# A change to a kernel

A Trainium2 kernel in raw Bass. Each change is traced through the code before it is run; then its result is given, and at the end why.

## The inputs

From the reference program:

~~~python
D_MODEL = 2048
BATCH = 1
SEQ = 512
DEPTH = 1
DEC_BATCH = 8
DEC_SEQ = 1
PAST_LEN = 2048
PAGE_SIZE = 128
HEAD_DIM = 64
D_RWKV = D_MODEL // 2
D_ATT = D_MODEL - D_RWKV
D_MIX = D_RWKV + D_ATT
N_RWKV_HEADS = D_RWKV // HEAD_DIM
N_ATT_HEADS = D_ATT // HEAD_DIM
LORA_W = 96
LORA_A = 96
SHIFT_W = 3 * D_RWKV + LORA_W + LORA_A
D_IN = SHIFT_W + D_RWKV + 4 * D_ATT
DIL_PATTERNS = ((128, 1), (512, 4), (2048, 16))
WIN_MAX = max(w for w, _ in DIL_PATTERNS)
BLK = 128
RMS_EPS = 1e-6
GN_EPS = 64e-5
L2_EPS = 1e-12
kernel_name = 'rwkv7_dilated_swa_parallel_heads_step'
_drawn_inputs = setup_inputs
def setup_inputs(seed: int = 0) -> dict:
    key = jax.random.key(seed)
    ks = jax.random.split(key, 24)
    f32 = jnp.float32
    buf = min(WIN_MAX, PAST_LEN)
    nrm = lambda k, shape, s: s * jax.random.normal(k, shape, f32)
    return {
        'x_prompt': nrm(ks[0], (BATCH, SEQ, D_MODEL), 1.0),
        'x_sample': nrm(ks[1], (DEC_BATCH, DEC_SEQ, D_MODEL), 1.0),
        'state_wkv': nrm(ks[2], (DEC_BATCH, N_RWKV_HEADS, HEAD_DIM, HEAD_DIM), 0.3),
        'state_shift': nrm(ks[3], (DEC_BATCH, SHIFT_W), 1.0),
        'cache_k_win': nrm(ks[4], (DEC_BATCH, buf, N_ATT_HEADS, HEAD_DIM), 1.0),
        'cache_v_win': nrm(ks[5], (DEC_BATCH, buf, N_ATT_HEADS, HEAD_DIM), 1.0),
        'norm_w': 1.0 + nrm(ks[6], (D_MODEL,), 0.05),
        'w_in': nrm(ks[7], (D_MODEL, D_IN), D_MODEL ** -0.5),
        'mu_shift': jax.random.uniform(ks[8], (SHIFT_W,), f32, 0.0, 1.0),
        'w0': jax.random.uniform(ks[9], (D_RWKV,), f32, -2.5, 0.5),
        'w_up': nrm(ks[10], (LORA_W, D_RWKV), 0.5 * LORA_W ** -0.5),
        'a0': nrm(ks[11], (D_RWKV,), 0.5),
        'a_up': nrm(ks[12], (LORA_A, D_RWKV), 0.5 * LORA_A ** -0.5),
        'k_k': 0.85 + nrm(ks[13], (D_RWKV,), 0.05),
        'k_a': 1.0 + nrm(ks[14], (D_RWKV,), 0.05),
        'r_k': nrm(ks[15], (N_RWKV_HEADS, HEAD_DIM), 0.1),
        'gn_w': 1.0 + nrm(ks[16], (D_RWKV,), 0.05),
        'gn_b': nrm(ks[17], (D_RWKV,), 0.05),
        'q_norm': 1.0 + nrm(ks[18], (HEAD_DIM,), 0.05),
        'k_norm': 1.0 + nrm(ks[19], (HEAD_DIM,), 0.05),
        'w_out': nrm(ks[20], (D_MIX, D_MODEL), D_MIX ** -0.5),
    }
def setup_inputs(seed=0):
    import zlib
    import numpy as np
    out = dict(_drawn_inputs(seed))
    spreads = {}
    factors = {'k_k': 3.301, 'gn_w': 2.974, 'gn_b': 3.022, 'q_norm': 8.0}
    for name, (base, spread) in spreads.items():
        noise = np.random.default_rng([zlib.crc32(name.encode()), seed]).standard_normal(out[name].shape)
        drawn = base * np.exp(spread * noise) if base else spread * noise
        out[name] = __import__('jax').numpy.asarray(drawn.astype(out[name].dtype))
    for name, factor in factors.items():
        out[name] = (out[name] * factor).astype(out[name].dtype)
    return out
~~~

## The kernel

This version passes the check below. Parts that the changes do not touch are left out, as marked.

~~~python
from contextlib import ExitStack
import numpy as np
import concourse.bass as bass
from concourse import mybir
from concourse.alu_op_type import AluOpType as ALU
ACT = mybir.ActivationFunctionType
F32 = mybir.dt.float32
F32R = mybir.dt.float32r
D = 2048
T = 512
NB = 8
TT = T + NB
HT = TT // 2
HD = 64
DR = D // 2
# ... lines 16 to 23 left out
C = 128
NC = T // C
MID = C // 2 - 1
LEVELS = 7
# ... lines 28 to 43 left out
def multiplicity(dist):
    dist = np.asarray(dist)
    ok = dist >= 0
    return ((ok & (dist <= 128)).astype(np.float32) + (ok & (dist % 4 == 0) & (dist <= 512))
            + (ok & (dist % 16 == 0) & (dist <= 2048))).astype(np.float32)
def constants():
    p = np.arange(128)[:, None]
    f = np.arange(128)[None, :]
    out = {}
    out["ident"] = (p == f)
# ... lines 54 to 63 stand in the diff
    out["place"] = p % 16 == np.arange(16)[None, :]
    out["gather"] = p // 16 == np.arange(NB)[None, :]
    ca = {k: np.ascontiguousarray(v, dtype=np.float32) for k, v in out.items()}
    slopes = 2.0 ** (-8.0 * np.arange(1, NH + 1) / NH)
    dist = (T - 128) + p - np.arange(T)[None, :]
    mult = multiplicity(dist)
# ... lines 70 to 79 left out
    at, n = {}, 0
    for k, v in table.items():
        at[k] = (n, n + v.shape[1])
        n += v.shape[1]
    return at, n
AT_A, NCA = layout(CONST_A)
AT_B, NCB = layout(CONST_B)
class Steps:
    def __init__(self, names, ahead=True):
        self.first = len(names) if ahead else 0
        self.names = names
        self.n = len(names)
        self.index = {k: j for j, k in enumerate(names)}
        assert len(self.index) == self.n
        self.turn = 0
    def at(self, i, name):
        return i * self.n + (self.first + self.index[name] + 1)
    def start(self, i):
        return i * self.n + self.first
    def one(self, name):
        assert self.names[self.turn % self.n] == name, (self.names[self.turn % self.n], name)
        self.turn += 1
        return 1
class Arena:
    def __init__(self, base, size):
        self.base, self.size, self.pos = base, size, 0
    def take(self, *shape):
        n = int(np.prod(shape))
        a = self.base[:, self.pos:self.pos + n]
        self.pos += n
        assert self.pos <= self.size, (self.pos, self.size)
        if len(shape) == 2:
            a = a.rearrange("p (a b) -> p a b", a=shape[0])
        elif len(shape) == 3:
            a = a.rearrange("p (a b c) -> p a b c", a=shape[0], b=shape[1])
        return a
# ... lines 116 to 123 stand in the diff
JS = [(h, b) for b in range(QB) for h in range(2)]
BEHIND_B = {"ssum": 6, "tokv": 2, "stok": 2, "qb": 14,
            **{f"s{b}": (4, 2, 2, 2)[b] for b in range(QB)},
# ... lines 127 to 135 left out
    out, at = {}, 0
# ... lines 137 to 140 left out
def build(nc, x_prompt, x_sample, state_wkv, state_shift, cache_k, cache_v, norm_w, w_in, mu_shift,
# ... lines 142 to 156 left out
    with ExitStack() as ctx:
# ... lines 158 to 166 left out
        CA = sb("CA", [128, NCA])
# ... lines 168 to 171 left out
        AREN = sb("AREN", [128, ARENA_N])
        ACC = [ctx.enter_context(nc.psum_tensor(f"acc{j}", [128, 2, 512], F32)) for j in range(2)]
        HB = ctx.enter_context(nc.psum_tensor("head_banks", [128, 4, 512], F32))
        ca = {k: CA[:, a:b] for k, (a, b) in AT_A.items()}
        ident, blk, blkmean = ca["ident"], ca["blk"], ca["blkmean"]
        def bc(a, n):
            return a.unsqueeze(1).to_broadcast([a.shape[0], n, a.shape[1]])
# ... lines 179 to 186 left out
        a_pe, a_act, a_dve, a_pool = sem("a_pe"), sem("a_act"), sem("a_dve"), sem("a_pool")
        b_pe, b_act, b_dve, b_pool = sem("b_pe"), sem("b_act"), sem("b_dve"), sem("b_pool")
        c_pe, c_act, c_dve, c_pool = sem("c_pe"), sem("c_act"), sem("c_dve"), sem("c_pool")
        s_passed = sem("waits_passed")
# ... lines 191 to 196 left out
        s_sst, o_sst = sem("sample_state_landed"), sem("sample_state_out")
# ... lines 198 to 222 left out
        GR = aa.take(NC, 8, C)
        NN = aa.take(2 * NC, C)
        RHS, U, S = aa.take(2, 128), aa.take(NC, 128), aa.take(NC, 128)
# ... lines 226 to 228 left out
        RV = aa.take(6, HD)
        V8, SA8, Y8 = aa.take(8), aa.take(8), aa.take(8)
        early = aa.pos
        SGW, KSQ, SSM, RN = aa.take(TT), aa.take(TT), aa.take(TT), aa.take(TT)
        LS, LC = aa.take(T), aa.take(NC, C + 1)
        E1, E2 = aa.take(NC, C + 1), aa.take(NC, C + 1)
# ... lines 235 to 243 stand in the diff
        Y, YC, YSQ = GBF[:, 0:TT], GBF[:, TT:2 * TT], GBF[:, 2 * TT:3 * TT]
        MIXO = BT
        lo = Arena(AREN, ARENA_N)
# ... lines 247 to 251 left out
        SL, SSL, QW = ba.take(2), ba.take(1), ba.take(2)
# ... lines 253 to 265 left out
        BTB = ba.take(2, T)
# ... lines 267 to 278 left out
        PE_P = Steps(["rows", "shift", *[f"x{k}" for k in range(KT)], "ltail"], ahead=False)
        ACT_P = Steps([*[f"{s}{t}" for t in (4, 0, 1, 2, 3) for s in ("sq", "ln", "rs")],
                       *[f"hi{k}" for k in range(KT)], "tanh", "ltail"], ahead=False)
        DVE_P = Steps(["zrow", "bias", "xn4", "xn0", "xn1", "xn2", "xn3", "rows", "shift",
                       *[f"lo{k}" for k in range(KT)],
# ... lines 284 to 308 stand in the diff
                        + [f"t{2 * b}", f"t{2 * b + 1}", f"o{b}"]]
        PE_B = Steps(["ssum", "tokk", "tokv", "stok", "qb", *seq, "sct", "pwt", "av", "avt"])
        ACT_B = Steps(["ln", "rn", "tokk", "tokv", "stok", "sgg", "ex0", "ex1",
                       *[x for j in range(nj) for x in [f"tp{j}"] + two_on("ex", j)], "sex", "pwc", "avc"])
        DVE_B = Steps(["kn", "qn", "sl", "gate",
# ... lines 314 to 316 left out
        POOL_B = Steps(["bt", "bts"])
# ... lines 318 to 330 left out
        def round_half(act, g, k, M=128):
# ... lines 332 to 334 left out
            act.activation(WH[:, k % 2, :, 0:M], WR[:, k % 4, :, 0:M], ACT.Copy).then_inc(s_hi, 1)
        def rest_half(pool, g, k, M=128):
# ... lines 337 to 340 left out
            pool.tensor_tensor(WL[:, k % 2, :, 0:M], WR[:, k % 4, :, 0:M],
                               WH[:, k % 2, :, 0:M].bitcast(F32), ALU.subtract).then_inc(s_lo, 1)
# ... lines 343 to 356 left out
        def evacuate(act, g, t, dst, M=128, at=None):
            act.wait_ge(s_half, g * 4 + (2 * t + 2 if at is None else at + 1))
            act.activation(dst, ACC[t % 2][0:M, :, 0:HT], ACT.Copy).then_inc(s_evac, 1)
# ... lines 360 to 364 left out
        def act_feed(act, span, g, name, dst, ahead=True):
# ... lines 366 to 374 left out
        def half_of(a, l, which):
            m = 2 ** l
# ... lines 377 to 385 stand in the diff
        block = ctx.enter_context(nc.Block())
        HBF = HB[:, :, :].rearrange("p a b -> p (a b)")
# ... lines 388 to 391 left out
        def w_half(off, i, k):
            cols = w_view[:, :, off:off + DR].rearrange("p t (i c) -> p t i c", i=PAIRS)
            return cols[:, 8 * (k % 2):8 * (k % 2) + 8, i, :]
        @block.sync
        def _(sp):
# ... lines 397 to 414 left out
            for s, n in ((o_tail, 32), (o_state, 32), (o_mix, 16), (o_sst, 16), (o_k, 16), (o_v, 16), (o_skv, 32),
                         (s_krow, 16), (s_vrow, 16), (c_dve, 2), (c_pe, 2), (o_y[0], 32), (o_y[1], 32)):
                sp.sem_inc(s, n)
# ... lines 418 to 422 left out
            def lora_up(i):
                if not isinstance(i, int) or i > 0:
                    sp.wait_ge(a_pe, PE_A.at(i - 1, "lora"))
# ... lines 426 to 434 left out
            def states_out(i):
                sp.wait_ge(a_dve, DVE_A.at(i, "ry"))
                sp.dma_start(half_t(wkv_s)[i], S1).then_inc(o_sst, 16)
# ... lines 438 to 455 left out
            def caches(i):
                if not isinstance(i, int) or i > 0:
                    sp.wait_ge(b_dve, DVE_B.at(i - 1, "pr2"))
                for n, (dst, view, s) in enumerate(((KC, kc_view, s_kc), (VC, vc_view, s_vc))):
                    if n == 1 and (not isinstance(i, int) or i > 0):
                        sp.wait_ge(b_pe, PE_B.at(i - 1, "av"))
                    cols = view.rearrange("s b (i c) -> s b i c", i=PAIRS)
                    sp.dma_start(dst[:, 0, :, :], cols[WIN - 128:WIN, :, i, :]).then_inc(s, 16)
                    sp.dma_start(dst[0:96, 1, :, :], cols[WIN - 512:WIN - 128:4, :, i, :]).then_inc(s, 16)
                    sp.dma_start(dst[0:96, 2, :, :], cols[0:WIN - 512:16, :, i, :]).then_inc(s, 16)
# ... lines 466 to 488 left out
            def x_again(m, t):
                cols = xp.rearrange("p t (m u c) -> p t m u c", u=2, c=128)
                scol = xs.rearrange("b (m u c) -> b m u c", u=2, c=128)
                sp.wait_ge(c_dve, done(0, m, 2))
                sp.dma_start(XR[:, t, :, :], cols[:, :, m, t, :]).then_inc(s_xr[t], 16)
# ... lines 494 to 496 left out
            for q, (a, b, pairs) in enumerate(((0, KT // 2, 0), (KT // 2, KT - 1, PAIRS - 1), (KT - 1, KT, PAIRS))):
                sp.wait_ge(o_mix, done(0, PAIRS + pairs, 16))
# ... lines 499 to 510 left out
        def _(pool):
            pool.sem_inc(a_pool, POOL_A.n)
            pool.sem_inc(b_pool, POOL_B.n)
# ... lines 514 to 517 left out
            def pair_a(i, g, ahead=True):
                def feed(name):
                    pool_feed(pool, span_a, g, name, ahead)
                pool.wait_ge(a_act, ACT_A.at(i, "sgg"))
# ... lines 522 to 542 stand in the diff
            pair_a(PAIRS - 1, group_b(0))
            def pair_b(i, g, ahead=True, fill=True):
                def feed(name):
                    if fill:
                        pool_feed(pool, span_b, g, name, ahead)
                feed("ssum")
                pool.wait_ge(b_dve, DVE_B.at(i, "sl"))
                pool.sem_inc(s_passed, 1)
                pool.wait_ge(s_cb, 16)
                for h in range(2):
                    bt = pool.tensor_scalar(BTB[:, h, :], cb["dist"], SL[:, h:h + 1], 1.0, ALU.mult, ALU.mult)
                bt.then_inc(b_pool, POOL_B.one("bt"))
# ... lines 555 to 562 left out
            for k in range(KT):
                pool.wait_ge(c_act, ACT_CP.at(0, f"hi{k}"))
                pool.tensor_tensor(XL[:, k, :], XL[:, k, :].bitcast(F32), XH[:, k, :].bitcast(F32),
                                   ALU.subtract).then_inc(c_pool, 1)
# ... lines 567 to 572 left out
        def _(pe):
            pe.sem_inc(a_pe, PE_A.n)
            pe.sem_inc(b_pe, PE_B.n)
            pe.wait_ge(s_const, 16)
            pe.wait_ge(s_rows, 16 * N_ROWS)
            pe.transpose(HB[:, 0, 0:ROWS], ROWT[0:ROWS, :], ident[0:ROWS, 0:ROWS]).then_inc(p_pe, PE_P.one("rows"))
# ... lines 579 to 612 left out
            def pair_a(i, g):
                def fill(name):
                    pe_fill(pe, span_a, g, name)
                def step(mm, name):
# ... lines 617 to 624 left out
                mm.then_inc(a_pe, PE_A.one("lora"))
# ... lines 626 to 629 left out
                mm.then_inc(a_pe, PE_A.one("kk"))
# ... lines 631 to 633 left out
                mm.then_inc(a_pe, PE_A.one("tail"))
                fill("tail")
                pe.wait_ge(a_dve, DVE_A.at(i, "prod"))
                pe.wait_ge(a_act, ACT_A.at(i, "tail"))
                for hf in range(2):
                    mm = pe.matmul(HB[:, 2 + hf, 0:HT], blk, T1[:, hf * HT:(hf + 1) * HT], start=True, stop=True)
                mm.then_inc(a_pe, PE_A.one("bonus"))
# ... lines 641 to 646 left out
                mm.then_inc(a_pe, PE_A.one("vec"))
# ... lines 648 to 669 left out
                pe.wait_ge(a_act, ACT_A.at(i, "vec"))
                grams(1, (0, 1))
                pe.wait_ge(a_dve, DVE_A.at(i, "g01"))
                grams(2, (2, 3))
                pe.wait_ge(a_dve, DVE_A.at(i, "g11"))
                transposed_n(0, 0, "nn01")
                pe.wait_ge(a_dve, DVE_A.at(i, "g20"))
                grams(3, (1, 2))
                pe.wait_ge(a_act, ACT_A.at(i, "nn01"))
                by_token("tokb", 0, BT)
                pe.wait_ge(a_dve, DVE_A.at(i, "g30"))
                by_token("tokk", 1, KTL)
                pe.wait_ge(a_dve, DVE_A.at(i, "g31"))
                by_token("tokv", 2, M3[:, 2])
                transposed_n(2, 3, "nn23")
                pe.wait_ge(a_act, ACT_A.at(i, "tokb"))
                for h in range(2):
                    mm = pe.matmul(HB[:, 0, 0:6 * HD], ca["spread"][0:NB, 128 * h:128 * (h + 1)],
                                   VEC[0:NB, :, HD * h:HD * (h + 1)], start=(h == 0), stop=(h == 1))
# ... lines 689 to 749 stand in the diff
                    if c:
                        pe.matmul(HB[:, 3, 0:128], AR[:, c, 0, :], S[:, c - 1, :], start=True, stop=False,
                                  skip_group_check=True)
                    for h in range(2):
                        cols = slice(HD * h, HD * (h + 1))
                        mm = pe.matmul(HB[:, 3, cols], GR[:, c, 4 * h + 2, :], TOKV[:, c, cols], start=(c == 0 and h == 0),
                                       stop=True, skip_group_check=True)
                    mm.then_inc(a_pe, PE_A.one(f"rhs{c}"))
                    fill(f"rhs{c}")
                    pe.wait_ge(a_act, ACT_A.at(i, f"rhs{c}"))
                    if c:
# ... lines 761 to 767 stand in the diff
                    pe.wait_ge(a_act, ACT_A.at(i, f"u{c}"))
                    if c:
                        pe.matmul(HB[:, 2, 0:128], ident, S[:, c - 1, :], start=True, stop=False)
# ... lines 771 to 777 left out
                    for h in range(2):
                        cols = slice(HD * h, HD * (h + 1))
# ... lines 780 to 809 left out
            def pair_b(i, g, last_one=False):
                def fill(name):
                    if not last_one:
                        pe_fill(pe, span_b, g, name)
                    elif name in BEHIND_LAST:
                        for n in BEHIND_LAST[name]:
                            mix_unit(n)
# ... lines 817 to 828 left out
                mm.then_inc(b_pe, PE_B.one("tokk"))
# ... lines 830 to 852 left out
                for b in range(QB):
# ... lines 854 to 864 left out
                    for t in range(b + 1):
                        for h in range(2):
                            cols = slice(HD * h, HD * (h + 1))
# ... lines 868 to 931 left out
        def _(act):
# ... lines 933 to 963 left out
            for k in range(1, 8):
# ... lines 965 to 969 left out
                if k == 3:
                    act.wait_ge(p_dve, DVE_P.at(0, "lmix"))
                    act.activation(TW[0:LORA, :], ML[0:LORA, 0, :], ACT.Tanh)
                    act.activation(AD[0:LORA, :], ML[0:LORA, 1, :], ACT.Copy).then_inc(p_act, ACT_P.one("tanh"))
                if k == 6:
                    act.wait_ge(p_pe, PE_P.at(0, "ltail"))
                    act.activation(LTAIL[0:NB + 1, :, :], HB[0:NB + 1, 0, 0:2 * LORA].rearrange("p (a b) -> p a b", a=2),
                                   ACT.Copy).then_inc(p_act, ACT_P.one("ltail"))
# ... lines 978 to 983 left out
            def pair_a(i, g, z_next):
                def feed(name):
                    act_feed(act, span_a, g, name, z_next)
# ... lines 987 to 989 left out
                act.wait_ge(a_pe, PE_A.at(i, "lora"))
# ... lines 991 to 1008 left out
                act.activation(DCS, SGW[:, T:TT], ACT.Exp, scale=-DEC).then_inc(a_act, ACT_A.one("dcs"))
                act.wait_ge(a_pe, PE_A.at(i, "tail"))
                act.wait_ge(o_tail, done(0, i, 32))
                act.activation(TAIL[0:NB + 1, :, :].rearrange("p a b -> p (a b)"), HB[0:NB + 1, 2, 0:384], ACT.Copy)\
                   .then_inc(a_act, ACT_A.one("tail"))
                act.wait_ge(a_act, ACT_A.at(i, "tail"))
# ... lines 1015 to 1019 left out
                act.wait_ge(a_pe, PE_A.at(i, "vec"))
                act.activation(VEC[0:NB, :, :].rearrange("p a b -> p (a b)"), HBF[0:NB, 0:768], ACT.Copy)\
                   .then_inc(a_act, ACT_A.one("vec"))
# ... lines 1023 to 1029 left out
                for name, bank, dst in (("tokb", 0, TOKB), ("tokk", 1, TOKK), ("tokv", 2, TOKV), ("nn23", 3, NN[:, 4:8, :])):
                    act.wait_ge(a_pe, PE_A.at(i, name))
                    act.activation(dst.rearrange("p a b -> p (a b)"), HB[:, bank, :], ACT.Copy)\
                       .then_inc(a_act, ACT_A.one(name))
                    feed(name)
                act.wait_ge(a_pe, PE_A.at(i, "bcast"))
# ... lines 1036 to 1053 stand in the diff
                    feed(f"rhs{c}")
                    act.wait_ge(a_pe, PE_A.at(i, f"u{c}"))
                    act.activation(U[:, c, :], HB[:, 0, 0:128], ACT.Copy, scale=-1.0).then_inc(a_act, ACT_A.one(f"u{c}"))
                    feed(f"u{c}")
                    feed(f"s{c}")
                    feed(f"y{c}")
                act.wait_ge(a_pe, PE_A.at(i, "st"))
                act.wait_ge(o_state, done(0, i, 32))
                act.activation(ST, HB[:, 3, 0:128], ACT.Copy).then_inc(a_act, ACT_A.one("st"))
                act.activation(Y[:, T:TT], HB[:, 3, 128:128 + NB], ACT.Copy)
                act.activation(Y[:, 0:T], HB[:, 1, :], ACT.Copy).then_inc(a_act, ACT_A.one("y"))
# ... lines 1065 to 1080 left out
            def next_a(i):
                def dst(s):
                    if s == 0:
                        act.wait_ge(a_pool, POOL_A.at(i, "gate"))
                        act.wait_ge(a_pe, PE_A.at(i, "tail"))
# ... lines 1086 to 1102 left out
            def mix_tile(k):
                act.wait_ge(s_mt[0 if k < KT // 2 else 1 if k < KT - 1 else 2], 16)
                act.activation(XH[:, k, :], XL[:, k, :].bitcast(F32), ACT.Copy).then_inc(c_act, ACT_CP.one(f"hi{k}"))
            def pair_b(i, g, fills=True):
                def dst(s):
                    if s == 0:
                        act.wait_ge(b_dve, DVE_B.at(i, "gate"))
                        act.wait_ge(b_pe, PE_B.at(i, "stok"))
                    return two(ZB[:, s, :])
                def feed(name):
                    if fills:
                        act_feed(act, span_b, g, name, dst, ahead=True)
# ... lines 1115 to 1239 left out
        def _(dve):
            dve.sem_inc(a_dve, DVE_A.n)
            dve.sem_inc(b_dve, DVE_B.n)
# ... lines 1243 to 1246 left out
            dve.memset(BIAS[:, 2:3], 0.5 * LNS * float(np.log(2.0))).then_inc(p_dve, DVE_P.one("bias"))
# ... lines 1248 to 1258 left out
            for k in range(KT):
                dve.wait_ge(p_act, ACT_P.at(0, f"hi{k}"))
                dve.scalar_tensor_tensor(out=XL[:, k, :], in0=HBF[:, 1024 * (k % 2):1024 * (k % 2) + TT],
                                         scalar=PT[:, ROW_NW + k:ROW_NW + k + 1], in1=XH[:, k, :].bitcast(F32),
                                         op0=ALU.mult, op1=ALU.subtract).then_inc(p_dve, DVE_P.one(f"lo{k}"))
# ... lines 1264 to 1298 left out
            def pair_a(i, next_shift=True):
                def after(name):
                    dve.wait_ge(a_dve, DVE_A.at(i, name))
                dve.wait_ge(a_dve, DVE_A.start(i))
                dve.tensor_copy(PGN, par_view[:, i, NPV - 2:NPV]).then_inc(a_dve, DVE_A.one("gnp"))
                dve.wait_ge(a_pe, PE_A.at(i, "kk"))
                dve.tensor_scalar(two(SSM), HB[:, 0:2, 0:HT], L2_EPS * L2_EPS, None, ALU.max)\
# ... lines 1306 to 1311 stand in the diff
                scan.then_inc(a_dve, DVE_A.one("scan"))
                after("scan")
                lsc = LS.rearrange("p (c t) -> p c t", c=NC)
                dve.tensor_tensor(LC[:, :, 1:C + 1], lsc, lsc[:, :, MID:MID + 1].to_broadcast([128, NC, C]), ALU.subtract)\
# ... lines 1316 to 1318 left out
                after("lc0")
                dve.tensor_copy(GL[:, NC - 1:NC], LC[:, NC - 1, C:C + 1]).then_inc(a_dve, DVE_A.one("gl0"))
# ... lines 1321 to 1327 stand in the diff
                   .then_inc(a_dve, DVE_A.one("kp"))
                after("kp")
# ... lines 1330 to 1332 left out
                dve.scalar_tensor_tensor(out=KK, in0=M3[:, 1], scalar=P_["k_k"], in1=RN, op0=ALU.mult, op1=ALU.mult)\
                   .then_inc(a_dve, DVE_A.one("kk"))
                after("kk")
                dve.wait_ge(a_act, ACT_A.at(i, "e1"))
                dve.tensor_tensor(AR[:, :, 0, :], by_chunk(KK), E1[:, :, 0:C], ALU.mult).then_inc(a_dve, DVE_A.one("at"))
# ... lines 1338 to 1341 left out
                dve.wait_ge(o_mix, done(0, i, 16))
                dve.wait_ge(a_act, ACT_A.at(i, "e2"))
                dve.tensor_tensor(by_chunk(BT), by_chunk(KKA), E2[:, :, 1:C + 1], ALU.mult).then_inc(a_dve, DVE_A.one("bt"))
                dve.tensor_tensor(by_chunk(KTL), by_chunk(KP), E2[:, :, 1:C + 1], ALU.mult).then_inc(a_dve, DVE_A.one("kt"))
                dve.wait_ge(a_pe, PE_A.at(i, "bonus"))
                dve.tensor_tensor(two(BON), HB[:, 2:4, 0:HT], two(M3[:, 2]), ALU.mult).then_inc(a_dve, DVE_A.one("bon"))
                causal = ca["causal"].rearrange("p (k t) -> p k t", k=2).unsqueeze(1).to_broadcast([128, 2, 2, C])
                def masked(c, h, bank):
                    dve.wait_ge(a_pe, PE_A.at(i, f"g{c}{h}"))
# ... lines 1351 to 1393 stand in the diff
                                             op0=ALU.mult, op1=ALU.mult)\
                       .then_inc(a_dve, DVE_A.one(f"s{c}"))
                r, w, kq, v, kk, kka = (RV[:, j, :] for j in range(6))
                row = lambda a: a.unsqueeze(1).to_broadcast([128, 8, HD])
                col = lambda a: a.unsqueeze(2).to_broadcast([128, 8, HD])
# ... lines 1399 to 1408 left out
                dve.tensor_tensor(PX, S0, row(kk), ALU.mult).then_inc(a_dve, DVE_A.one("p1"))
                after("p1")
                dve.tensor_reduce(SA8, PX, mybir.AxisListType.X, ALU.add).then_inc(a_dve, DVE_A.one("sa"))
# ... lines 1412 to 1416 left out
                dve.tensor_tensor(S1, S1, PX, ALU.subtract).then_inc(a_dve, DVE_A.one("sb"))
# ... lines 1418 to 1425 left out
                dve.tensor_reduce(Y8, PX, mybir.AxisListType.X, ALU.add).then_inc(a_dve, DVE_A.one("ry"))
                after("ry")
                dve.tensor_tensor(PXF[:, 0:128].rearrange("p (j v) -> p j v", v=8),
                                  ca["place"].unsqueeze(2).to_broadcast([128, 16, 8]),
                                  Y8.unsqueeze(1).to_broadcast([128, 16, 8]), ALU.mult).then_inc(a_dve, DVE_A.one("ye"))
                state(3)
                dve.wait_ge(a_pe, PE_A.at(i, "mean"))
                dve.tensor_tensor(two(YC), two(Y), HB[:, 0:2, 0:HT], ALU.subtract).then_inc(a_dve, DVE_A.one("yc"))
# ... lines 1434 to 1442 left out
                dve.wait_ge(a_pool, POOL_A.at(i, "gate"))
# ... lines 1444 to 1451 left out
            dve.wait_ge(o_sst, done(0, PAIRS, 16))
            dve.wait_ge(o_state, done(0, PAIRS, 32))
            dve.wait_ge(o_tail, done(0, PAIRS, 32))
# ... lines 1455 to 1457 left out
            def pair_b(i):
                def after(name):
                    dve.wait_ge(b_dve, DVE_B.at(i, name))
# ... lines 1461 to 1474 left out
                dve.tensor_tensor(GGB, GGB, ZB[:, 3, :], ALU.mult).then_inc(b_dve, DVE_B.one("gate"))
# ... lines 1476 to 1508 left out
                    dve.tensor_tensor_reduce(out=PP[:, j % 2, 0:n], in0=EE[:, j % 2, 0:n], in1=cb["mult"][:, T - n:T],
                                             scale=1.0, scalar=0.0, op0=ALU.mult, op1=ALU.add,
                                             accum_out=ZS[:, j:j + 1]).then_inc(b_dve, DVE_B.one(f"pm{j}"))
# ... lines 1512 to 1573 left out
~~~

## The check

Each version is built for the chip and then run in the instruction-level simulator with its race detector on. The run must end, and the outputs must be finite and agree with the reference within bounds. A version can fail by a data race, a semaphore race, a deadlock, NaN or inf, wrong values, a read of memory that it has not written, or a refusal by the build. The simulator fills memory that was never written with NaN and refuses most reads of bytes that still belong to an earlier tile.

## Change 1, to the kernel above

~~~diff
--- before.py
+++ after.py
@@ -54,10 +54,14 @@
     out["blk"] = (p // HD == f // HD)
     out["blkmean"] = (p // HD == f // HD) / HD
     out["causal"] = np.concatenate([p < f, p <= f], axis=1)
+    q = np.arange(64)[:, None]
+    g = np.arange(64)[None, :]
+    both = lambda a: np.concatenate([a, a], axis=0)
+    out["ident64"] = both(q == g)
     for lv in range(LEVELS - 1):
         m = 2 ** lv
-        out[f"lev{lv}"] = (p // (2 * m) == f // (2 * m)) & (p % (2 * m) >= m) & (f % (2 * m) < m)
-    out["lev0t"] = out["lev0"].T
+        out[f"lev{lv}t"] = both((q // (2 * m) == g // (2 * m)) & (q % (2 * m) < m) & (g % (2 * m) >= m))
+    out["lev0"] = both((q // 2 == g // 2) & (q % 2 > g % 2))
     out["ones"] = np.ones((128, C))
     out["spread"] = np.concatenate([(p == f // 16) & (f // 8 % 2 == h) for h in range(2)], axis=1)
     out["group"] = p % 8 == np.arange(8)[None, :]
@@ -116,8 +120,8 @@
 LV = range(1, LEVELS)
 GRAMS = ("g00", "g01", "g10", "g11", "g20", "g21", "nn01", "g30", "g31")
 UNITS = 4 * KT
-BEHIND_A = {"lora": 4, "kk": 3, "tail": 5, "bonus": 6, "vec": 1, "g21": 1, "tokb": 3, "nn23": 1, "bcast": 10,
-            **{f"qt{l}": 1 for l in LV if l < LEVELS - 1}, "qt6b": 1, "dx6b": 1,
+BEHIND_A = {"lora": 4, "kk": 3, "tail": 6, "bonus": 8, "vec": 2, "g21": 1, "tokb": 3, "nn23": 2, "bcast": 6,
+            "qt6b": 1, "dx6b": 1,
             **{f"{s}{c}": 1 for c in range(NC) for s in ("rhs", "u", "s")},
             **{f"y{c}": 1 for c in range(NC)}, "st": 2, "mean": 3}
 QB = T // 128
@@ -235,9 +239,9 @@
         KP, KK, KKA, T1 = aa.take(TT), aa.take(TT), aa.take(TT), aa.take(TT)
         late = Arena(AREN, ARENA_N)
         late.pos = early
-        NM = [late.take(8, C), late.take(8, C)]
-        X, XT, QT = late.take(8, C), late.take(8, C), late.take(8, C)
+        X, XT, QT = late.take(8, 64), late.take(8, 64), late.take(8, 64)
         PX, S1 = late.take(8, HD), late.take(8, HD)
+        XTF = late.take(8, C)
         assert late.pos <= aa.pos
         PXF = PX.rearrange("p a b -> p (a b)")
         GBF = GR.rearrange("p a b c -> p (a b c)")
@@ -284,25 +288,27 @@
                        "lz", "ldiff", "lds", "lmix"], ahead=False)
         last = LEVELS - 1
         PE_A = Steps(["lora", "kk", "tail", "bonus", "vec", *GRAMS, "tokb", "tokk", "tokv", "nn23", "bcast",
-                      *[f"{s}{l}" for l in LV if l < last for s in ("qt", "dy", "dx")],
+                      *[x for l in LV if l < last
+                        for x in (f"qt{l}a", f"qt{l}b", f"dy{l}a", f"dx{l}a", f"dy{l}b", f"dx{l}b")],
                       *[f"{s}{last}{h}" for s in ("qt", "dx") for h in "ab"],
                       *[f"{s}{c}" for c in range(NC) for s in ("rhs", "u", "s", "y")],
                       "st", "mean", "var"])
         ACT_A = Steps(["ksq", "sgw", "sga", "sgg", "ln", "rn", "e1", "e2", "g", "dcs", "tail", "vec",
                        "nn01", "tokb", "tokk", "tokv", "nn23", "rv",
-                       *[f"qt{l}" for l in LV],
+                       "fa", "q6b", "fb",
                        *[f"{s}{c}" for c in range(NC) for s in ("rhs", "u")],
                        "st", "y", "ysq", "yln", "yrs"])
         DVE_M = Steps(["par", "dsh", "dss", "mix"], ahead=False)
         DVE_A = Steps(["gnp", "ssm", "scan", "lcm", "lc0", "gl0", "gl", "t1", "kp", "prod",
                        "kk", "at", "kka", "rt", "bt", "kt", "bon",
-                       "g00", "g01", "g10", "g11", "g20", "g21", "xma", "xa", "xtma", "xta",
-                       "g30", "g31", "xmb", "xb", "xtmb", "xtb",
-                       *[f"{s}{l}" for l in LV if l < last for s in ("qt", "xt", "x")],
-                       *[f"{s}{last}" for s in ("qt", "xa", "xb")],
+                       "g00", "g01", "g10", "g11", "g20", "g21", "xtma", "xt0a", "g30", "g31", "xma", "x0a",
+                       "xtmb", "xt0b", "xmb", "x0b",
+                       *[x for l in LV if l < last
+                         for x in (f"q{l}a", f"q{l}b", f"xt{l}a", f"x{l}a", f"xt{l}b", f"x{l}b")],
+                       "q6a", "xf6a", "xf6b",
                        "s0", "vm", "v8", "p1", "sa", "sw", "s1", "p2", "sb", "p3", "s2", "sc", "p4", "ry", "ye", "s3",
                        "yc", "yn", "yb", "ym"])
-        POOL_A = Steps(["gate", *[f"nm{l}" for l in LV if l < last]])
+        POOL_A = Steps(["gate", "zf"])
         nj = len(JS)
         two_on = lambda s, j: [f"{s}{j + 2}"] if j + 2 < nj else []
         seq = ["s0"] + [x for b in range(QB) for x in ([f"s{b + 1}"] if b + 1 < QB else [])
@@ -377,9 +383,11 @@
             if len(a.shape) == 2:
                 return a.rearrange("p (n u m) -> p n u m", u=2, m=m)[:, :, which, :]
             return a.rearrange("p q (n u m) -> p q n u m", u=2, m=m)[:, :, :, which, :]
-        def blocks_at(l):
-            top, low = slice(0, 64), slice(64, 128)
-            return ((top, 3, 1), (low, 0, 2)) if l % 2 else ((top, 1, 3), (low, 2, 0))
+        BLOCKS = (slice(0, 64), slice(64, 128))
+        def four(h):
+            return slice(0, 4) if h == "a" else slice(4, 8)
+        def each(h):
+            return range(0, 4) if h == "a" else range(4, 8)
         half_t = lambda a: a.rearrange("b (i h) (c v) k -> i b (h c) v k", i=PAIRS, v=8)
         def done(count, i, n):
             return i * n + (1 + count) * n
@@ -522,21 +530,9 @@
                 pool.tensor_tensor(GG, GG, Z[:, 3, 1:TT + 1], ALU.mult).then_inc(a_pool, POOL_A.one("gate"))
                 for name in ("lora", "kk", "tail", "bonus", "vec", *GRAMS):
                     feed(name)
-                for l in range(1, last):
-                    if l == 1:
-                        pool.wait_ge(a_act, ACT_A.at(i, "nn23"))
-                        pool.wait_ge(a_dve, DVE_A.at(i, "bt"))
-                    elif l > 2:
-                        pool.wait_ge(a_pe, PE_A.at(i, f"qt{l - 2}"))
-                    pool.tensor_tensor(NM[(l - 1) % 2], NN, bc(ca[f"lev{l}"], 8), ALU.mult)\
-                        .then_inc(a_pool, POOL_A.one(f"nm{l}"))
-                    if l == 1:
-                        for name in ("tokb", "tokk", "tokv", "nn23", "bcast"):
-                            feed(name)
-                    if l > 1:
-                        for s in ("qt", "dy", "dx"):
-                            feed(f"{s}{l - 1}")
-                for name in PE_A.names[PE_A.index[f"qt{last - 1}"]:]:
+                pool.wait_ge(a_dve, DVE_A.at(i, "bt"))
+                pool.memset(XTF[:, :, 0:64], 0.0).then_inc(a_pool, POOL_A.one("zf"))
+                for name in PE_A.names[PE_A.index["tokb"]:]:
                     feed(name)
             for i in range(0, PAIRS - 1):
                 pair_a(i, group_a(i + 1))
@@ -689,61 +685,57 @@
                 mm.then_inc(a_pe, PE_A.one("bcast"))
                 fill("bcast")
                 for l in range(1, last):
-                    blocks = blocks_at(l)
-                    nm = NM[(l - 1) % 2]
-                    pe.wait_ge(a_pool, POOL_A.at(i, f"nm{l}"))
-                    if l == 1:
-                        pe.wait_ge(a_act, ACT_A.at(i, "rv"))
-                        pe.wait_ge(a_dve, DVE_A.at(i, "xtb"))
+                    for h, bank in (("a", 0), ("b", 2)):
+                        if l == 1:
+                            pe.wait_ge(a_act, ACT_A.at(i, "rv"))
+                            pe.wait_ge(a_dve, DVE_A.at(i, f"xt0{h}"))
+                        else:
+                            pe.wait_ge(a_dve, DVE_A.at(i, f"x{l - 1}{h}"))
+                        pe.sem_inc(s_passed, 1)
+                        for q in each(h):
+                            for k in BLOCKS:
+                                mm = pe.matmul(HB[k, bank, (q % 4) * 64:(q % 4 + 1) * 64], NN[k, q, k], XT[k, q, :],
+                                               start=True, stop=True)
+                        mm.then_inc(a_pe, PE_A.one(f"qt{l}{h}"))
+                    for h, bank_y, bank_x in (("a", 1, 0), ("b", 3, 2)):
+                        pe.wait_ge(a_dve, DVE_A.at(i, f"q{l}{h}"))
+                        if l == 1:
+                            pe.wait_ge(a_dve, DVE_A.at(i, f"x0{h}"))
+                        pe.sem_inc(s_passed, 1)
+                        for q in each(h):
+                            for k in BLOCKS:
+                                mm = pe.matmul(HB[k, bank_y, (q % 4) * 32:(q % 4 + 1) * 32], X[k, q, :],
+                                               half_of(QT[k, q, :], l, 1), start=True, stop=True)
+                        mm.then_inc(a_pe, PE_A.one(f"dy{l}{h}"))
+                        for q in each(h):
+                            for k in BLOCKS:
+                                mm = pe.matmul(HB[k, bank_x, (q % 4) * 32:(q % 4 + 1) * 32], QT[k, q, :],
+                                               half_of(X[k, q, :], l, 0), start=True, stop=True)
+                        mm.then_inc(a_pe, PE_A.one(f"dx{l}{h}"))
+                top, low = BLOCKS
+                for h, bank in (("a", 0), ("b", 1)):
+                    pe.wait_ge(a_dve, DVE_A.at(i, f"x{last - 1}{h}"))
+                    pe.sem_inc(s_passed, 1)
+                    for q in each(h):
+                        mm = pe.matmul(HB[top, bank, (q % 4) * 64:(q % 4 + 1) * 64], NN[low, q, top], XT[low, q, :],
+                                       start=True, stop=True)
+                    mm.then_inc(a_pe, PE_A.one(f"qt{last}{h}"))
+                    fill(f"qt{last}{h}")
+                for h, bank in (("a", 2), ("b", 3)):
+                    if h == "a":
+                        pe.wait_ge(a_dve, DVE_A.at(i, "q6a"))
                     else:
-                        pe.wait_ge(a_dve, DVE_A.at(i, f"xt{l - 1}"))
+                        pe.wait_ge(a_act, ACT_A.at(i, "q6b"))
                     pe.sem_inc(s_passed, 1)
-                    for q in range(8):
-                        for k, bank, _ in blocks:
-                            mm = pe.matmul(HB[k, bank, q * 64:(q + 1) * 64], nm[k, q, k], XT[k, q, k],
-                                           start=True, stop=True)
-                    mm.then_inc(a_pe, PE_A.one(f"qt{l}"))
-                    fill(f"qt{l}")
-                    pe.wait_ge(a_act, ACT_A.at(i, f"qt{l}"))
-                    pe.wait_ge(a_dve, DVE_A.at(i, f"qt{l}"))
-                    pe.sem_inc(s_passed, 1)
-                    for q in range(8):
-                        for k, _, bank in blocks:
-                            mm = pe.matmul(HB[k, bank, q * 32:(q + 1) * 32], X[k, q, k],
-                                           half_of(QT[k, q, k], l, 1), start=True, stop=True)
-                    mm.then_inc(a_pe, PE_A.one(f"dy{l}"))
-                    fill(f"dy{l}")
-                    for q in range(8):
-                        for k, bank, _ in blocks:
-                            mm = pe.matmul(HB[k, bank, q * 32:(q + 1) * 32], QT[k, q, k],
-                                           half_of(X[k, q, k], l, 0), start=True, stop=True)
-                    mm.then_inc(a_pe, PE_A.one(f"dx{l}"))
-                    fill(f"dx{l}")
-                for h in range(2):
-                    if h == 0:
-                        pe.wait_ge(a_dve, DVE_A.at(i, f"xt{last - 1}"))
-                        pe.sem_inc(s_passed, 1)
-                    for q in range(4):
-                        mm = pe.matmul(HB[0:64, 1 + h, q * 64:(q + 1) * 64], NN[64:128, 4 * h + q, 0:64],
-                                       XT[64:128, 4 * h + q, 64:128], start=True, stop=True)
-                    mm.then_inc(a_pe, PE_A.one(f"qt{last}{'ab'[h]}"))
-                    fill(f"qt{last}{'ab'[h]}")
-                for h in range(2):
-                    if h == 0:
-                        pe.wait_ge(a_dve, DVE_A.at(i, f"x{last - 1}"))
-                        pe.wait_ge(a_act, ACT_A.at(i, f"qt{last}"))
-                    else:
-                        pe.wait_ge(a_dve, DVE_A.at(i, f"qt{last}"))
-                    pe.sem_inc(s_passed, 1)
-                    for q in range(4):
-                        mm = pe.matmul(HB[0:64, (3, 0)[h], q * 64:(q + 1) * 64], X[0:64, 4 * h + q, 0:64],
-                                       QT[0:64, 4 * h + q, 64:128], start=True, stop=True)
-                    mm.then_inc(a_pe, PE_A.one(f"dx{last}{'ab'[h]}"))
-                    fill(f"dx{last}{'ab'[h]}")
+                    for q in each(h):
+                        mm = pe.matmul(HB[top, bank, (q % 4) * 64:(q % 4 + 1) * 64], X[top, q, :], QT[top, q, :],
+                                       start=True, stop=True)
+                    mm.then_inc(a_pe, PE_A.one(f"dx{last}{h}"))
+                    fill(f"dx{last}{h}")
                 for c in range(NC):
                     if c == 0:
-                        pe.wait_ge(a_dve, DVE_A.at(i, f"xb{last}"))
-                        pe.wait_ge(a_act, ACT_A.at(i, f"qt{last}"))
+                        pe.wait_ge(a_dve, DVE_A.at(i, "xf6b"))
+                        pe.wait_ge(a_pool, POOL_A.at(i, "zf"))
                     else:
                         pe.wait_ge(a_dve, DVE_A.at(i, f"s{c - 1}"))
                         pe.wait_ge(a_act, ACT_A.at(i, f"rhs{c - 1}"))
@@ -761,7 +753,7 @@
                         pe.wait_ge(a_act, ACT_A.at(i, f"u{c - 1}"))
                     for h in range(2):
                         cols = slice(HD * h, HD * (h + 1))
-                        mm = pe.matmul(HB[:, 0, cols], XT[:, 2 * c + h, :], RHS[:, c % 2, cols],
+                        mm = pe.matmul(HB[:, 0, cols], XTF[:, 2 * c + h, :], RHS[:, c % 2, cols],
                                        start=(h == 0), stop=True, skip_group_check=True)
                     mm.then_inc(a_pe, PE_A.one(f"u{c}"))
                     fill(f"u{c}")
@@ -1036,18 +1028,19 @@
                 act.activation(RV.rearrange("p a b -> p (a b)"), HB[:, 0, 0:6 * HD], ACT.Copy)\
                    .then_inc(a_act, ACT_A.one("rv"))
                 feed("bcast")
-                for l in range(1, last):
-                    act.wait_ge(a_pe, PE_A.at(i, f"qt{l}"))
-                    act.activation(QT[0:64, :, 0:64], HB[0:64, blocks_at(l)[0][1], :].rearrange("p (q t) -> p q t", q=8), ACT.Copy)\
-                       .then_inc(a_act, ACT_A.one(f"qt{l}"))
-                    for s in ("qt", "dy", "dx"):
-                        feed(f"{s}{l}")
-                act.wait_ge(a_pe, PE_A.at(i, f"qt{last}a"))
-                act.activation(QT[0:64, 0:4, 64:128], HB[0:64, 1, 0:256].rearrange("p (q t) -> p q t", q=4),
-                               ACT.Copy).then_inc(a_act, ACT_A.one(f"qt{last}"))
-                for s in ("qt", "dx"):
-                    for h in "ab":
-                        feed(f"{s}{last}{h}")
+                def whole(h):
+                    act.wait_ge(a_pool, POOL_A.at(i, "zf"))
+                    act.wait_ge(a_dve, DVE_A.at(i, f"xt{last - 1}{h}"))
+                    for k in BLOCKS:
+                        full = act.activation(XTF[k, four(h), k], XT[k, four(h), :], ACT.Copy)
+                    full.then_inc(a_act, ACT_A.one(f"f{h}"))
+                whole("a")
+                act.wait_ge(a_pe, PE_A.at(i, "qt6b"))
+                act.activation(QT[0:64, 4:8, :].rearrange("p a b -> p (a b)"), HB[0:64, 1, 0:256], ACT.Copy)\
+                   .then_inc(a_act, ACT_A.one("q6b"))
+                whole("b")
+                for s in ("qt6b", "dx6b"):
+                    feed(s)
                 for c in range(NC):
                     act.wait_ge(a_pe, PE_A.at(i, f"rhs{c}"))
                     act.activation(RHS[:, c % 2, :], HB[:, 3, 0:128], ACT.Copy).then_inc(a_act, ACT_A.one(f"rhs{c}"))
@@ -1306,6 +1299,7 @@
                    .then_inc(a_dve, DVE_A.one("ssm"))
                 by_chunk = lambda a: a[:, 0:T].rearrange("p (c t) -> p c t", c=NC)
                 dve.wait_ge(a_act, ACT_A.at(i, "sgw"))
+                dve.wait_ge(o_sst, done(0, i, 16))
                 for c in range(NC):
                     scan = dve.tensor_tensor_scan(LS[:, c * C:(c + 1) * C], ca["ones"], SGW[:, c * C:(c + 1) * C], 0.0,
                                                   ALU.mult, ALU.add)
@@ -1321,7 +1315,6 @@
                 dve.tensor_tensor(GL[:, 0:NC - 1], LC[:, 0:NC - 1, C], LC[:, 1:NC, 0], ALU.subtract)\
                    .then_inc(a_dve, DVE_A.one("gl"))
                 dve.wait_ge(a_act, ACT_A.at(i, "sga"))
-                dve.wait_ge(o_sst, done(0, i, 16))
                 dve.tensor_scalar(T1, A_, 1.0, P_["k_a"], ALU.subtract, ALU.mult).then_inc(a_dve, DVE_A.one("t1"))
                 after("t1")
                 dve.scalar_tensor_tensor(out=KP, in0=T1, scalar=1.0, in1=M3[:, 1], op0=ALU.add, op1=ALU.mult)\
@@ -1351,43 +1344,49 @@
                     dve.tensor_tensor(GR[:, c, 4 * h:4 * h + 4, :].rearrange("p (s k) t -> p s k t", s=2),
                                       HB[:, bank, :].rearrange("p (s k t) -> p s k t", s=2, k=2), causal, ALU.mult)\
                        .then_inc(a_dve, DVE_A.one(f"g{c}{h}"))
-                def blocks_of_two(hn, c):
-                    xh, xth = X[:, 2 * c:2 * c + 4, :], XT[:, 2 * c:2 * c + 4, :]
-                    dve.wait_ge(a_act, ACT_A.at(i, "nn01" if hn == "a" else "nn23"))
-                    dve.tensor_tensor(xh, NN[:, 2 * c:2 * c + 4, :], bc(ca["lev0"], 4), ALU.mult)\
-                       .then_inc(a_dve, DVE_A.one(f"xm{hn}"))
-                    after(f"xm{hn}")
-                    dve.tensor_tensor(xh, bc(ident, 4), xh, ALU.subtract).then_inc(a_dve, DVE_A.one(f"x{hn}"))
-                    dve.tensor_tensor(xth.rearrange("p (c h) t -> p c h t", h=2),
-                                      GR.rearrange("p c (h x) t -> p c h x t", h=2)[:, c:c + 2, :, 0, :],
-                                      ca["lev0t"].unsqueeze(1).unsqueeze(1).to_broadcast([128, 2, 2, C]), ALU.mult)\
-                       .then_inc(a_dve, DVE_A.one(f"xtm{hn}"))
-                    after(f"xtm{hn}")
-                    dve.tensor_tensor(xth, bc(ident, 4), xth, ALU.subtract).then_inc(a_dve, DVE_A.one(f"xt{hn}"))
+                def first_xt(h, c):
+                    xth = XT[:, four(h), :]
+                    for k in BLOCKS:
+                        xm = dve.tensor_tensor(xth[k].rearrange("p (c h) t -> p c h t", h=2),
+                                               GR.rearrange("p c (h x) t -> p c h x t", h=2)[k, c:c + 2, :, 0, k],
+                                               ca["lev0t"][k].unsqueeze(1).unsqueeze(1).to_broadcast([64, 2, 2, 64]), ALU.mult)
+                    xm.then_inc(a_dve, DVE_A.one(f"xtm{h}"))
+                    after(f"xtm{h}")
+                    dve.tensor_tensor(xth, bc(ca["ident64"], 4), xth, ALU.subtract).then_inc(a_dve, DVE_A.one(f"xt0{h}"))
+                def first_x(h):
+                    xh = X[:, four(h), :]
+                    dve.wait_ge(a_act, ACT_A.at(i, "nn01" if h == "a" else "nn23"))
+                    for k in BLOCKS:
+                        xm = dve.tensor_tensor(xh[k], NN[k, four(h), k], bc(ca["lev0"][k], 4), ALU.mult)
+                    xm.then_inc(a_dve, DVE_A.one(f"xm{h}"))
+                    after(f"xm{h}")
+                    dve.tensor_tensor(xh, bc(ca["ident64"], 4), xh, ALU.subtract).then_inc(a_dve, DVE_A.one(f"x0{h}"))
                 for c, banks in enumerate(((2, 3), (0, 1), (2, 3), (1, 2))):
                     if c == 3:
-                        blocks_of_two("a", 0)
+                        first_xt("a", 0)
                     for h in range(2):
                         masked(c, h, banks[h])
-                blocks_of_two("b", 2)
+                first_x("a")
+                first_xt("b", 2)
+                first_x("b")
+                for l in range(1, last):
+                    for h, bank in (("a", 0), ("b", 2)):
+                        dve.wait_ge(a_pe, PE_A.at(i, f"qt{l}{h}"))
+                        dve.tensor_tensor(QT[:, four(h), :], HB[:, bank, 0:256].rearrange("p (q t) -> p q t", q=4),
+                                          bc(ca[f"lev{l}t"], 4), ALU.mult).then_inc(a_dve, DVE_A.one(f"q{l}{h}"))
+                    for h, bank_y, bank_x in (("a", 1, 0), ("b", 3, 2)):
+                        for name, to, dst, bank, which in (("dy", "xt", XT, bank_y, 1), ("dx", "x", X, bank_x, 0)):
+                            dve.wait_ge(a_pe, PE_A.at(i, f"{name}{l}{h}"))
+                            part = half_of(dst[:, four(h), :], l, which)
+                            dve.tensor_tensor(part, part, HB[:, bank, 0:128].rearrange("p (q n m) -> p q n m", q=4, m=2 ** l),
+                                              ALU.subtract).then_inc(a_dve, DVE_A.one(f"{to}{l}{h}"))
                 quarter = lambda a: a.rearrange("p (q t) -> p q t", q=4)
-                for l in range(1, last):
-                    dve.wait_ge(a_pe, PE_A.at(i, f"qt{l}"))
-                    dve.tensor_copy(QT[64:128, :, 64:128], HB[64:128, blocks_at(l)[1][1], :].rearrange("p (q t) -> p q t", q=8))\
-                       .then_inc(a_dve, DVE_A.one(f"qt{l}"))
-                    for name, step, dst, which in (("dy", "xt", XT, 1), ("dx", "x", X, 0)):
-                        dve.wait_ge(a_pe, PE_A.at(i, f"{name}{l}"))
-                        for k, bank_x, bank_t in blocks_at(l):
-                            part = half_of(dst[k, :, k], l, which)
-                            sub = dve.tensor_tensor(part, part, HB[k, bank_t if which else bank_x, 0:256]
-                                                    .rearrange("p (q n m) -> p q n m", q=8, m=2 ** l), ALU.subtract)
-                        sub.then_inc(a_dve, DVE_A.one(f"{step}{l}"))
-                dve.wait_ge(a_pe, PE_A.at(i, f"qt{last}b"))
-                dve.tensor_copy(QT[0:64, 4:8, 64:128], quarter(HB[0:64, 2, 0:256])).then_inc(a_dve, DVE_A.one(f"qt{last}"))
-                for h in range(2):
-                    dve.wait_ge(a_pe, PE_A.at(i, f"dx{last}{'ab'[h]}"))
-                    dve.tensor_scalar(XT[0:64, 4 * h:4 * h + 4, 64:128], quarter(HB[0:64, (3, 0)[h], 0:256]), -1.0, None,
-                                      ALU.mult).then_inc(a_dve, DVE_A.one(f"x{'ab'[h]}{last}"))
+                dve.wait_ge(a_pe, PE_A.at(i, "qt6a"))
+                dve.tensor_copy(QT[0:64, 0:4, :], quarter(HB[0:64, 0, 0:256])).then_inc(a_dve, DVE_A.one("q6a"))
+                for h, bank in (("a", 2), ("b", 3)):
+                    dve.wait_ge(a_pe, PE_A.at(i, f"dx6{h}"))
+                    dve.tensor_scalar(XTF[0:64, four(h), 64:128], quarter(HB[0:64, bank, 0:256]), -1.0, None,
+                                      ALU.mult).then_inc(a_dve, DVE_A.one(f"xf6{h}"))
                 def state(c):
                     dve.wait_ge(a_pe, PE_A.at(i, f"s{c}"))
                     dve.scalar_tensor_tensor(out=S[:, c, :], in0=HB[:, 2, 0:128], scalar=G[:, c:c + 1], in1=blk,
~~~

### Trace

1. Hunks in diff order.
 - Constants: `lev{l}t`, `lev0` and `ident64` become [128, 64] tables.
 - `BEHIND_A`: unit counts move.
 - Arena: `NM` goes; `X`, `XT`, `QT` shrink to 8×64; `XTF` (8×128) is added after `PX`, `S1`.
 - Step lists: `a_pe`, `a_act`, `a_dve`, `a_pool` are renumbered.
 - `blocks_at` gives way to `BLOCKS`, `four`, `each`.
 - Pool: the `nm` products give way to one `memset` of `XTF[:, :, 0:64]`.
 - PE: levels run in halves a and b, in banks 0/1 and 2/3.
 - ACT: copies of `XT` into `XTF`, and `q6b`.
 - DVE: the wait on `o_sst` moves from before `t1` to before `scan`; `first_x`, `first_xt`, masked `QT` and `xf6` are new.

2. Algebra. Is a mask applied after the product equal to a mask applied before it? Before a level, `XT` is block diagonal in blocks of m. For row f in the top half and column t in the bottom half of one 2m block, the sum over p uses only the m block of t. That gives the same terms as the old `NN*lev`. `lev{l}t` keeps `q % (2m) < m` and `g % (2m) >= m`. At l=1 m=2, at l=3 m=8, at l=5 m=32 and n=1; `half_of` always yields 32 columns. Level 6 takes `NN[low, q, top]` with `XT[low]`, then `X[top].T @ QT[top]`, negated into `XTF[0:64, ., 64:128]`. The values agree.

3. `XTF` coverage. Top-left and low-right come from ACT `whole`, top-right from `xf6a`/`xf6b`, low-left from the memset. ACT waits `zf` and `xt5{h}`. PE waits `xf6b` and `zf`, and `u0` waits ACT `rhs0`, which is later than `fb`. Every byte is written before `u0`.

4. Step order. DVE issues `xtma, xt0a, g30, g31, xma, x0a, xtmb, xt0b, xmb, x0b`, the listed order. Per level it issues `q a, q b, xt a, x a, xt b, x b`, also as listed. PE issues `qt a, qt b, dy a, dx a, dy b, dx b`. ACT issues `rv, fa, q6b, fb`. The `one` assertions hold. No cycle shows: `qt1a` needs `xt0a` and `rv`; `dy1a` needs `q1a` and `x0a`; `qt2a` needs `x1a`; ACT `fa` needs `zf` and `xt5a`.

5. Banks between engines. `qt{l}a` writes bank 0, read by `q{l}a`. `dx{l}a` reuses bank 0 after waiting `q{l}a`; `dy{l}a` uses bank 1. `qt{l+1}a` waits `x{l}a`, the last reader of bank 0, and that count includes `xt{l}a` on bank 1. Half b does the same with banks 2 and 3. At l=1 the wait on `rv` covers ACT's earlier reads of all four banks. At level 6, `qt6b` (bank 1) follows `xt5a`; `dx6a` and `dx6b` (banks 2, 3) follow the wait on `x5b`. `rhs0` on bank 3 follows `xf6b`, and bank 1 for `y0` follows the wait on `q6b`. Cross-engine banks close.

6. Banks between row tiles. `HB[k, bank, ...]` for both `k` in `BLOCKS` now writes one bank, with operands on partitions 0-63 and then 64-127, nothing waiting between. The old `blocks_at` gave them separate banks. The Trainium skill's PSUM page quotes AWS that different row tiles may not access one bank at the same time, yet measured the error for one bank × quadrant. The outputs here are in different quadrants. This stays a possible hazard, not a certain one.

7. DVE operands. `NN[k]` and `lev0[k]` start in the same quadrant, and subtractions take one PSUM input. In-place `after("xtma")` and `after("xma")` guard the read-after-write. At later levels the PE wait chain orders `XT` and `X` reuse. Legal.

8. Arena within one pair. Offsets from `early`, in floats: `SGW` 0-520, `KSQ` 520-1040, `SSM` 1040-1560, `RN` 1560-2080, `LS` 2080-2592, `LC` 2592-3108, `E1` 3108-3624. Late: `X` 0-512, `XT` 512-1024, `QT` 1024-1536, `PX` 1536-2048, `S1` 2048-2560, `XTF` 2560-3584. The memset waits DVE `bt`, which comes after `at`, `rt` and the wait on `e2`, so `LS`, `LC` and `E1` are free of the printed readers. `dcs` reads `SGW[:, 512:520]` under `XT`; PE's grams wait ACT `vec`, later than `dcs`, and DVE's `g` steps wait those grams before `first_xt`. This closes.

9. Arena across pairs. `S1` is read by DMA: `sp.wait_ge(a_dve, DVE_A.at(i, "ry"))`, then `sp.dma_start(half_t(wkv_s)[i], S1).then_inc(o_sst, 16)`. Formerly `S1` lay at 5632-6144, under `KKA` (5180-5700) and `T1` (5700-6220). The wait before `t1` came before both writes. Now it lies under `LS` and also under `RN` columns 488-520, i.e. 2048-2080. Does the moved wait cover both?

10. For pair 1, `dve.wait_ge(o_sst, done(0, 1, 16))` needs 32: the starting 16 and pair 0's store. It stands after `ssm` was incremented and before `scan`, so `LS` is covered. `RN` is filled by ACT's `rn`, which sits before `e1` in `ACT_A`. Its input is the norm sum finished by `ssm`, and `KK` later reads all of `RN` as `in1=RN`. Nothing in that data path depends on `scan`. `ssm` is issued before the `o_sst` wait, so waiting on `ssm` does not pass that wait on. The lines issuing `ln` and `rn` are left out; the diff leaves them unaltered, and the old layout gave ACT no reason to wait on `o_sst`.

11. Could another route order them? Pair 1's `ssm` waits PE `kk`, and the DVE chain reaches back to pair 0's `ry`, which starts the store but does not await it. The printed ACT waits are on `a_pe`, `a_dve`, `o_tail`, `o_state`, none on `o_sst`. Thus pair 0's DMA read of `S1[:, 0:32]` and pair 1's ACT write of `RN[:, 488:520]` are unordered in the printed lines. `SSM` over `PX` (1536-1560) is milder: its readers are compute steps of the previous pair, finished before pair 1's `kk`.

12. `BEHIND_A`. The old sum is 39+23=62, the new 35+23=58, and `UNITS` is 64 if `KT` is 16. The old sum did not equal 64 either, so the omitted span code must place a remainder; how is not printed.

13. Forecast. The first fault expected is a write-after-read race on the 32 columns shared by `S1` and `RN`, from pair 1 on. Second is the row tiles sharing a bank, the same category. The span count ranks last. The algebra and step order look sound.

Verdict before the run: it fails with a data race (chance of passing: 27 in 100).

### Result

The version failed with a data race.

~~~text
RaceCondition: Single-core race (core 0)
READ(AREN) without proper synchronization with prior op WRITE(AREN) which is DVE instruction #65, but this READ is only synchronized with DVE instructions through #64.
Prior Instruction I-16877 : DVE TensorTensor wait:S[a_pe]>=80 out=[dt.float32@AREN_set+11678:[[26000, 128], [1, 512]]] in=[dt.float32@head_banks_set:[[2048, 128], [1, 512]], dt.float32@CA_set+384:[[1568, 128], [0, 2], [1, 256]]] op=AluOpType.mult  update:S[a_dve]++1
Current Instruction I-16884 : DVE TensorTensor out=[dt.float32@AREN_set+19254:[[26000, 64], [1, 256]]] in=[dt.float32@AREN_set+10654:[[26000, 64], [512, 4], [1, 64]], dt.float32@CA_set+704:[[1568, 64], [0, 2], [0, 2], [1, 64]]] op=AluOpType.mult 
~~~

## Trying a fix

The prior write at `AREN_set+11678` is `g10`. The current read starts 1024 floats lower, at 10654, and takes four blocks 512 apart: `g00`, `g01`, `g10`, `g11`. It is `first_xt("a", 0)`, top block. `masked(2, h)` learns from PE only of the wait on `g01`; PE waits for `g11` after issuing the grams of chunk 2. The old helper first waited on ACT `nn01`, behind that `g11` wait; the change moved that wait to `first_x`. `first_xt` must wait for its last gram, `g{c + 1}1`, itself. A second missing wait, found in steps 9 to 11, is mended too: `S1` starts at 2048, `RN` ends at 2080, and the `o_sst` wait after `ssm` leaves ACT `rn` likely unordered. Placing it before `ssm` covers both `RN` and `LS`.

~~~diff
--- before.py
+++ after.py
@@ -1296,9 +1296,9 @@
                 dve.tensor_copy(PGN, par_view[:, i, NPV - 2:NPV]).then_inc(a_dve, DVE_A.one("gnp"))
                 dve.wait_ge(a_pe, PE_A.at(i, "kk"))
+                dve.wait_ge(o_sst, done(0, i, 16))
                 dve.tensor_scalar(two(SSM), HB[:, 0:2, 0:HT], L2_EPS * L2_EPS, None, ALU.max)\
                    .then_inc(a_dve, DVE_A.one("ssm"))
                 by_chunk = lambda a: a[:, 0:T].rearrange("p (c t) -> p c t", c=NC)
                 dve.wait_ge(a_act, ACT_A.at(i, "sgw"))
-                dve.wait_ge(o_sst, done(0, i, 16))
                 for c in range(NC):
                     scan = dve.tensor_tensor_scan(LS[:, c * C:(c + 1) * C], ca["ones"], SGW[:, c * C:(c + 1) * C], 0.0,
@@ -1347,4 +1347,5 @@
                 def first_xt(h, c):
                     xth = XT[:, four(h), :]
+                    after(f"g{c + 1}1")
                     for k in BLOCKS:
                         xm = dve.tensor_tensor(xth[k].rearrange("p (c h) t -> p c h t", h=2),
~~~

For half a the wait counts `g10` and `g11`; for half b it counts all of chunks 2 and 3. Both name steps already issued, so they cannot deadlock. No step or increment is added. The earlier `o_sst` wait orders `RN` only if ACT `ln` waits for `ssm`, which is likely, and it could block if the left-out SP order needs a later step first. The row tiles sharing a bank and the changed unit counts remain as risks that the first fault may have hidden. Chance of passing: 77 in 100.

The patched version passed the check.

The run confirms that the two patches together end the reported race; the version was not run on a chip. The `g11` wait supplies the missing order; for half b it is redundant, since `after("xma")` already counts `g31`. The moved `o_sst` wait was not tested alone, and "A second missing wait, found" states as fact what rests on left-out lines.

## Why change 1 failed

The message itself gives the deciding rule: on DVE, queue order does not order a read after a write. The Trainium skill's VectorE page agrees, but it measured that one intervening DVE op removes the stale read. Here `g20` and `g21` intervene even after `g11`, so by that measurement likely only the checker objects. Before the change, `after(f"xm{hn}")` also stood ahead of the multiply, with a count past `g21`.

The trace in hindsight. The forecast was right, but by a wrong cause. Steps 9 to 11 decided it on `S1` against `RN`. No run reported that pair, and the patched version moves the `o_sst` wait as well, so its pass does not show that the move was needed. If another ordering exists, it is likely in left-out lines; step 10 admits that the lines issuing `ln` and `rn` are not shown.

Step 13 is false: "The first fault expected is a write-after-read race on the 32 columns shared by `S1` and `RN`"; the first was `g10` to the XT multiply.

Step 11 is false: "The printed ACT waits are on `a_pe`, `a_dve`, `o_tail`, `o_state`"; waits on `a_act` and `a_pool` also stand in the printed `pair_a`.

Step 7 is wrong to close with "Legal": it checked in-place reads and missed the read of `GR`. Step 6's row tiles sharing a bank remain in the patched version; the chip question stays open. Step 12's remainder stopped nothing.

To carry over. When a block that reads a buffer written earlier on the same engine is split or moved ahead of a wait, list every operand it reads and find the completion wait or explicit drain that covers its last writer; a wait on another engine's step covers, of this engine's work, only what that engine had waited for, itself or through other engines' waits, before that step.
